# A change to a kernel

A Trainium2 kernel in raw Bass. Each change is traced through the code before it is run; then its result is given, and at the end why.

## The inputs

From the reference program:

~~~python
D_MODEL = 1024
BATCH = 1
SEQ = 512
DEPTH = 2
DEC_BATCH = 8
DEC_SEQ = 1
PAST_LEN = 4096
PAGE_SIZE = 128
N_META = 16
A_HEADS = 4
A_DK = 128
A_DV = 128
A_QK = A_HEADS * A_DK
A_VW = A_HEADS * A_DV
CONV_W = 4
CHUNK = 64
B_HEADS = 8
B_NOPE = 64
B_ROPE = 32
B_DV = 64
Q_RANK = 384
KV_RANK = 256
ROPE_BASE = 10000.0
Q_BLOCK = 128
ATTN_SCALE = (B_NOPE + B_ROPE) ** -0.5
D_FF = 2816
DN_ALPHA = (2 * DEPTH) ** 0.25
DN_BETA = (8 * DEPTH) ** -0.25
LN_EPS = 1e-5
RMS_EPS = 1e-6
IN_SIZES = (Q_RANK, KV_RANK, B_ROPE, 2 * A_QK, A_VW, A_VW, A_HEADS, A_HEADS, D_MODEL, D_MODEL)
N_IN = sum(IN_SIZES)
kernel_name = "hybrid_mlstm_mla_macaron_deepnorm_step"
F32 = jnp.float32
~~~

The reference program's inputs, by name, type and shape:

~~~text
x_prompt: float32 [1, 512, 1024]
x_sample: float32 [8, 1, 1024]
cache_ckv: float32 [2, 320, 128, 256]
cache_krope: float32 [2, 320, 128, 32]
page_table: int32 [8, 32]
state_C: float32 [2, 8, 4, 128, 128]
state_n: float32 [2, 8, 4, 128]
state_m: float32 [2, 8, 4]
state_conv: float32 [2, 8, 3, 1024]
meta: float32 [16, 1024]
w_in: float32 [2, 1024, 4776]
b_in: float32 [2, 4776]
conv_w: float32 [2, 4, 1024]
conv_b: float32 [2, 1024]
mh_g: float32 [2, 512]
q_norm_g: float32 [2, 384]
kv_norm_g: float32 [2, 256]
w_uq: float32 [2, 384, 8, 96]
w_uk: float32 [2, 256, 8, 64]
w_uv: float32 [2, 256, 8, 64]
w_pa: float32 [2, 512, 1024]
w_pb: float32 [2, 512, 1024]
w_o: float32 [2, 1024, 1024]
ffn1_up: float32 [2, 1024, 5632]
ffn1_down: float32 [2, 2816, 1024]
ffn2_up: float32 [2, 1024, 5632]
ffn2_down: float32 [2, 2816, 1024]
ln_g: float32 [2, 3, 1024]
ln_b: float32 [2, 3, 1024]
~~~

## The kernel

This version passes the check below. Parts that the changes do not touch are left out, as marked.

~~~python
from contextlib import ExitStack
import numpy as np
import concourse.bass as bass
from concourse import mybir
F32 = mybir.dt.float32
F32R = mybir.dt.float32r
BF16 = mybir.dt.bfloat16
I32 = mybir.dt.int32
ALU = mybir.AluOpType
ACT = mybir.ActivationFunctionType
AX = mybir.AxisListType
P = 128
D_MODEL, SEQ, DEPTH, DEC, PAST, PAGE = 1024, 512, 2, 8, 4096, 128
N_META, HA, DK, CONV_W = 16, 4, 128, 4
# ... lines 15 to 34 left out
PROJ = 6 + 3 * HA + 2 * HA
# ... lines 36 to 74 left out
        before, start = self.base, self.n
# ... lines 76 to 80 left out
def hybrid_decoder_program(nc, A, O):
    ctx = ExitStack()
    with ctx:
# ... lines 84 to 101 left out
        AUX = cursor[0]
# ... lines 103 to 121 left out
        ident = place("ident", [P, P], F32)
# ... lines 123 to 144 left out
        conv_in = place("conv_in", [DEC * 3, 2 * HA * DK], F32, AUX)
# ... lines 146 to 209 left out
        win = place("win", [P, 2 * HA, DEC, CONV_W], F32, at(o1))
# ... lines 211 to 270 left out
        ps = ctx.enter_context(nc.psum_tensor("ps", [P, 8, 512], F32))
# ... lines 272 to 295 left out
        waited = sem("waited")
# ... lines 297 to 304 left out
        st_loaded, convst_turned, convst_read, pre_zeroed = sems("st_loaded convst_turned convst_read pre_zeroed")
        proj_read, conv_done, conv_silu = sems("proj_read conv_done conv_silu")
        gate_f, gate_rows, gate_exp = sems("gate_f gate_rows gate_exp")
        turned, turned_read = sems("turned turned_read")
        ch_in, ch_dec, ch_we, ch_own, ch_mix, ch_out, ch_max, ch_rden, ch_abs, ch_done = sems(
            "ch_in ch_dec ch_we ch_own ch_mix ch_out ch_max ch_rden ch_abs ch_done")
# ... lines 311 to 335 left out
        def _(sp):
# ... lines 337 to 345 left out
            sp.dma_start(ident[:], A["ident"]).then_inc(x_loaded[0], 16)
# ... lines 347 to 387 left out
            with sp.Fori(0, DEPTH) as l:
# ... lines 389 to 417 left out
                sp.dma_start(conv_in[:, :], A["state_conv"][one].rearrange("o b j c -> (o b j) c")).then_inc(st_loaded, 16)
                sp.dma_start(n_in[:, :], A["state_n"][one].rearrange("o b h d -> (o b h) d")).then_inc(st_loaded, 16)
                sp.dma_start(m0[:, :], A["state_m"][one].rearrange("o b h -> h (o b)"), allow_slow_non_contiguous=True).then_inc(st_loaded, 16)
# ... lines 421 to 481 left out
        def _(pool):
# ... lines 483 to 505 left out
            with pool.Fori(0, DEPTH) as l:
                nc.gpsimd.tensor_copy(page_rows[:, :], page_base[:, :]).then_inc(idx_made, 1)
                pool.wait_ge(idx_made, l + 1)
                pool.sem_inc(waited, 1)
                nc.gpsimd.tensor_scalar(page_base[:, :], page_base[:, :], float(16 * N_POOL), None, ALU.add)
                pool.wait_ge(w_used, l * B_ALL + B_IN + 4)
                pool.sem_inc(waited, 1)
# ... lines 513 to 516 left out
                pool.sem_inc(waited, 1)
# ... lines 518 to 522 left out
                pool.sem_inc(waited, 1)
# ... lines 524 to 532 left out
                pool.sem_inc(waited, 1)
# ... lines 534 to 536 left out
                pool.sem_inc(waited, 1)
                load_unit(2)
                load_unit(3)
                for u in range(PAGE_BUFFERS, 2 * DEC):
                    pool.wait_ge(u_out, l * 4 * DEC + 2 * (u - PAGE_BUFFERS) + 2 + 4)
                    pool.sem_inc(waited, 1)
                    load_unit(u)
                pool.wait_ge(u_out, l * 4 * DEC + 2 * (2 * DEC - 1) + 4)
                pool.sem_inc(waited, 1)
                nc.gpsimd.dma_start(uv[:, :, :], A["w_uv"][one].rearrange("o (k p) h d -> p (o k) (h d)", p=P)).then_inc(ukv_loaded, 16)
                pool.wait_ge(u_out, l * 4 * DEC + 4 * DEC + 4)
                pool.sem_inc(waited, 1)
        @block.tensor
        def _(pe):
            mm, turn = nc.tensor.matmul, nc.tensor.transpose
# ... lines 552 to 559 left out
                    for n, (w, part) in enumerate(THREE):
                        for half in range(2):
                            ins = mm(ps[0:m, 2 * p + half, 0:HT], w[:, s, off + t_ * m:off + t_ * m + m],
                                     x[part][:, k0 + t_, half * HT:(half + 1) * HT],
                                     start=first and t_ == 0 and n == 0, stop=last and t_ == tiles - 1 and n == 2)
                return ins
            XX, HH, YY = (x_hi, x_lo), (h_hi, h_lo), (y_hi, y_lo)
            pe.sem_inc(w_used, SLOTS)
            pe.sem_inc(u_out, 4)
            for kt in range(KT):
                pe.wait_ge(x_loaded[kt // 4], 64 if kt // 4 else 80)
                if kt >= 4:
                    pe.wait_ge(xl_made, KT + kt - 3)
                col = (kt % 4) * 1024 + 72
                for c in range(NCH + 1):
                    n = CH if c < NCH else DEC
                    ins = turn(psf[:, col + c * CH:col + c * CH + n], xt[0:n, c, kt * P:(kt + 1) * P], ident[0:n, 0:n])
                ins.then_inc(tile_made, 1)
            pe.wait_ge(const_loaded, 16 * 5)
            def keep_warm(bank, count, first=0, cols=256):
                warm = ones[:, :].bitcast(BF16)
                for _ in range(count):
                    mm(ps[:, bank, first:first + cols], warm[:, 0:P], warm[:, 0:cols], start=True, stop=True, skip_group_check=True)
            def half(hf):
                return slice(hf * HT, (hf + 1) * HT)
            def mean(m, hf):
                pe.wait_ge(summed, m * 3 + hf + 2)
                for part in range(2):
                    ins = mm(ps[:, 4 + hf, 0:HT], ones[:, :], tmp[:, part, half(hf)], start=part == 0, stop=part == 1)
                ins.then_inc(mean_done, 1)
            def part_sums(m, hf):
                for nt in range(KT):
                    pe.wait_ge(squared, m * SUMS + hf * (KT + 1) + nt + 1)
                    j = nt % 4
                    ins = mm(ps[32 * j:32 * j + 32, 6 + hf, 0:HT], ones[:, 0:32], sq_t[:, nt, half(hf)], start=nt < 4, stop=nt >= 4, skip_group_check=True)
                ins.then_inc(var_acc, 1)
            def variance(m, hf):
                pe.wait_ge(squared, m * SUMS + (hf + 1) * (KT + 1))
                mm(ps[:, 6 + hf, 0:HT], ones[:, :], sq_t[:, 0, half(hf)], start=True, stop=True).then_inc(var_acc, 1)
            def piece(bank, k, tiles, x, hf, first, last, k0=0):
                for t_ in tiles:
                    for n, (w, part) in enumerate(THREE):
                        ins = mm(ps[:, bank, 0:HT], w[:, k % SLOTS, t_ * P:(t_ + 1) * P], x[part][:, k0 + t_, half(hf)],
                                 start=first and t_ == tiles[0] and n == 0, stop=last and t_ == tiles[-1] and n == 2)
                return ins
            def skewed(l, m, tiles):
                made = (m + 1) * X_TILES
                for hf in range(2):
# ... lines 608 to 613 stand in the diff
                            ins = piece(2 * p + hf, tiles[p][0][0], (kt,), XX, hf, kt == 0, kt == KT - 1)
                            if hf and kt == KT - 1:
                                ins.then_inc(w_used, 1)
                        if hf == 0 and kt == 5:
                            mean(m, 1)
                    for p in range(2, len(tiles)):
                        for n, (k, k0, parts) in enumerate(tiles[p]):
                            if hf == 0:
                                ready(l, k)
                            if hf == 0 and p == len(tiles) - 1 and n == len(tiles[p]) - 1:
                                part_sums(m, 1)
                                piece(2 * p, k, range(0, 2), XX, 0, n == 0, False, k0=k0)
                                variance(m, 1)
                                piece(2 * p, k, range(2, parts), XX, 0, False, True, k0=k0)
                                continue
                            ins = piece(2 * p + hf, k, range(parts), XX, hf, n == 0, n == len(tiles[p]) - 1, k0=k0)
                            if hf:
                                ins.then_inc(w_used, 1)
            def strassen(l, f, k_up):
                ff = l * 2 + f
                def group(r, bank, xs, k0, cols, i, par, first, opened=True):
                    k = k_up + 4 + par * GROUPS + r
                    ready(l, k, i, 2 * GROUPS)
                    if first and r in (Q2, Q3, Q1, A22):
                        pe.wait_ge(x_diff, ff * 8 + {Q2: 4, Q3: 5, Q1: 7, A22: 8}[r])
                    for kt in range(4):
                        for n, (w, part) in enumerate(THREE):
                            ins = mm(ps[:, bank, 0:HT], half_slot(w, r)[:, kt * P:(kt + 1) * P], xs[part][:, k0 + kt, cols],
                                     start=opened and kt == 0 and n == 0, stop=kt == 3 and n == 2, skip_group_check=True)
                    ins.then_inc(w_used, 1)
                def diff(n):
                    return (t_hi[:, n], t_lo[:, n])
                def pair_groups(i, par, first):
                    p = i * 2 + par
                    joined, read = ff * UP_JOINED + p * 7 + 2, ff * UP_READ + p * 3 + 2
                    b = 4 * par
                    if first:
                        pe.wait_ge(up_read, ff * UP_READ + par + 1)
                        pe.wait_ge(up_joined, ff * UP_JOINED + par + 1)
                    else:
                        pe.wait_ge(up_read, read - 6 + S_G1)
                    t1, t2 = half(0), half(1)
                    group(A11, b, XX, 0, t1, i, par, first)
                    if not first:
                        pe.wait_ge(up_joined, joined - 14 + S_U2)
                    group(Q2, b + 1, diff(1), 0, slice(0, HT), i, par, first)
                    if not first:
                        pe.wait_ge(up_joined, joined - 14 + S_C21)
                    group(Q3, b + 2, diff(2), 0, slice(0, HT), i, par, first)
# ... lines 663 to 676 left out
            def ffn(l, f, k_up, k_dn, x_needed):
# ... lines 678 to 687 left out
                def two_tiles(i):
                    for c, n in enumerate(DOWN_TILES):
                        for nt in range(2):
                            ready(l, k_dn + 12 * i + 2 * c + nt)
                        for t_ in range(n):
                            if i == 0:
                                pe.wait_ge(hl_made, l * 44 + f * FT + 8 * c + t_ + 1 + 2)
                            for nt in range(2):
                                s = (k_dn + 2 * c + nt) % SLOTS
                                for m_, (w, part) in enumerate(THREE):
                                    for hf in range(2):
                                        ins = mm(ps[:, 2 * nt + hf, 0:HT], w[:, s, t_ * P:(t_ + 1) * P], HH[part][:, 8 * c + t_, half(hf)],
                                                 start=c == t_ == m_ == 0, stop=c == 2 and t_ == n - 1 and m_ == 2)
                                if t_ == n - 1:
                                    ins.then_inc(w_used, 1)
                        if i == c == 0:
                            pe.wait_ge(up_joined, (ff + 1) * UP_JOINED)
                            if f == 0:
                                pe.wait_ge(prm_loaded, (l + 1) * 13 * 16)
                                turn(ps[:, 6, 0:R_LNG], prm_rows[:, :], ident[0:R_LNG, 0:R_LNG])
                                turn(ps[:, 6, R_LNG:R_END], prm_rows2[:, :], ident[0:R_END - R_LNG, 0:R_END - R_LNG]).then_inc(prm_turned, 1)
                def one_tile(nt):
                    for c, n in enumerate(DOWN_TILES):
                        k = k_dn + 3 * nt + c
                        ready(l, k)
                        product(DOWN_BANKS[nt], k, n, P, HH, c == 0, c == 2, k0=8 * c).then_inc(w_used, 1)
                two_tiles(0)
                one_tile(2)
                if f == 0:
                    pe.wait_ge(prm_ready, l + 1)
                one_tile(3)
                pe.wait_ge(res_done, l * 24 + f * 16 + 2 + 2)
                two_tiles(1)
                pe.wait_ge(res_done, l * 24 + f * 16 + 3 + 2)
                one_tile(6)
                m = l * 3 + 2 * f
                pe.wait_ge(res_done, l * 24 + f * 16 + KT)
                k = k_dn + 3 * (KT - 1)
                for c, n in enumerate((8, 8, 6)):
                    ready(l, k + c)
                    ins = piece(2, k + c, range(n), HH, 0, c == 0, c == 2, k0=8 * c)
                ins.then_inc(tile_made, 1)
                piece(3, k, range(0, 3), HH, 1, True, False)
                mean(m, 0)
                piece(3, k, range(3, 8), HH, 1, False, False).then_inc(w_used, 1)
                piece(3, k + 1, range(8), HH, 1, False, False, k0=8).then_inc(w_used, 1)
                piece(3, k + 2, range(0, 2), HH, 1, False, False, k0=16)
                part_sums(m, 0)
                piece(3, k + 2, range(2, 4), HH, 1, False, False, k0=16)
# ... lines 737 to 749 stand in the diff
                b = 4 + c % 4
                if c >= 4:
                    pe.wait_ge(kv_read, l * 7 + c - 3)
                for r in range(2):
                    turn(ps[0:n, b, r * P:(r + 1) * P], ckv[:, r, sl], ident[:, :])
                turn(ps[0:n, b, KV_RANK:KV_RANK + ROPE], misc[64:96, sl], ident[64:96, 64:96]).then_inc(kv_turned, 1)
            def mlstm(l):
                pe.wait_ge(proj_read, l * PROJ + 18 + 4)
                for c in range(NCH + 1):
                    n = CH if c < NCH else DEC
                    for h in range(HA):
                        ins = turn(ps[0:n, c, h * P:(h + 1) * P], v_fm[:, h, c * CH:c * CH + n], ident[:, :])
                    ins.then_inc(turned, 1)
                for g in range(2):
                    if g == 1:
                        pe.wait_ge(turned_read, l * 9 + 1)
                    for i in range(4):
                        ins = turn(ps[0:3 + DEC, (7 + g) % 8, i * P:(i + 1) * P], pre[:, 4 * g + i, NP_TOK:NP_TOK + 3 + DEC], ident[:, :])
                    ins.then_inc(turned, 1)
                def gate_part(t_, half, first, last):
                    k = B_QK + 3 * HA + t_
                    if first == 0:
                        if half == 0:
                            ready(l, k)
                        pe.wait_ge(proj_read, l * PROJ + 18 + 2 * t_ + half + 4)
                    for kt in range(first, last):
                        for n, (w, part) in enumerate(THREE):
                            ins = mm(ps[:, 3, 0:HT], w[:, k % SLOTS, kt * P:(kt + 1) * P], XX[part][:, kt, half * HT:(half + 1) * HT],
                                     start=kt == 0 and n == 0, stop=kt == KT - 1 and n == 2)
                    if last == KT:
                        ins.then_inc(w_used if half else tile_made, 1)
                pe.wait_ge(turned_read, l * 9 + 4)
                gate_part(0, 0, 0, KT)
                pe.wait_ge(conv_silu, l * 9 + 9)
                pe.wait_ge(gate_exp, l * 3 + 3)
                pe.wait_ge(turned_read, l * 9 + 9)
                def chunk_in(c):
                    sl = slice(c * CH, (c + 1) * CH)
                    mm(ps[0:CH, 0, 0:HA * CH], row_a[:, sl], ident[0:HA, 0:HA].unsqueeze(2).to_broadcast([HA, HA, CH]), start=True, stop=False)
                    for h in range(HA):
                        mm(ps[0:CH, 0, h * CH:(h + 1) * CH], ident[0:HA, h:h + 1].to_broadcast([HA, CH]), row_p[:, sl], start=False, stop=False)
                    mm(ps[0:CH, 0, 0:HA * CH], ident_b[:, :], mask_b[:, :].unsqueeze(1).to_broadcast([CH, HA, CH]), start=False, stop=True).then_inc(ch_in, 1)
                    for h in range(HA):
                        mm(ps[0:CH, 1, h * CH:(h + 1) * CH], qk[:, HA + h, sl], qk[:, h, sl], start=True, stop=True)
                    for h in range(HA):
                        ins = turn(ps[0:CH, 6, h * P:(h + 1) * P], qk[:, HA + h, sl], ident[:, :])
                    ins.then_inc(ch_in, 1)
                    if c:
                        pe.wait_ge(ch_we, (l * NCH + c) * 2)
                    chunk_we(c, 0)
                def chunk_we(c, part):
                    for h in range(HA):
                        ins = mm(ps[:, 2, h * CH:(h + 1) * CH], ident[0:HA, h:h + 1].to_broadcast([HA, P]), row_we[:, part, c * CH:(c + 1) * CH], start=True, stop=True)
                    ins.then_inc(ch_in, 1)
                def state_bank(h):
                    return ps[:, 7, h * (DK + 2):(h + 1) * (DK + 2)] if h < HA - 1 else ps[:, 4, HA * CH:HA * CH + DK + 2]
                chunk_in(0)
                gate_part(0, 1, 0, KT)
                for c in range(NCH):
                    sm_c, wk_c = (s_m, s_m2)[c % 2], (w_k, w_k2)[c % 2]
                    pe.wait_ge(ch_own, l * NCH + c + 1)
                    pe.wait_ge(ch_we, (l * NCH + c) * 2 + 1)
                    chunk_we(c, 1)
                    if c + 1 < NCH:
                        chunk_in(c + 1)
                    gate_part(1 + c // 2, c % 2, 0, KT)
                    if c:
                        pe.wait_ge(ch_done, l * NCH + c)
                    mm(ps[:, 5, 0:HA * CH], ones[0:CH, :], sm_c[:, :, :], start=True, stop=False, skip_group_check=True)
                    for h in range(HA):
                        mm(state_bank(h), wk_c[:, h, :], v_tok[:, c, h, :], start=True, stop=True, skip_group_check=True)
                    for h in range(HA):
                        mm(ps[:, 4, h * CH:(h + 1) * CH], v_tok[:, c, h, 0:DK], sm_c[:, h, :], start=True, stop=False, skip_group_check=True)
                        if h == 0:
# ... lines 824 to 829 stand in the diff
                    mm(ps[:, 0, h * 24:h * 24 + 16], one_h, row_we[:, :, NP_TOK:TOK], start=True, stop=True)
# ... lines 831 to 836 stand in the diff
                for b in range(DEC + 1):
                    if b < DEC:
                        if b >= 2:
                            pe.wait_ge(c_new, l * DEC + b - 1)
                        row_b = ident_r[:, b:b + 1].to_broadcast([DEC, P])
# ... lines 842 to 847 stand in the diff
                            ins = mm(ps[:, 7, h * DEC + b - 1:h * DEC + b], c_smp[:, (b - 1) % 4, h, :], qk[:, h, NP_TOK + b - 1:NP_TOK + b], start=True, stop=True)
                        ins.then_inc(c_read, 1)
                pe.wait_ge(smp_h, l + 1)
                pe.wait_ge(n_rows_made, l * 2 + 2)
                for h in range(HA):
                    if h >= 2:
                        pe.wait_ge(hn_cent, l * HA + h - 1)
                    for half in range(2):
                        ins = mm(ps[:, 2 * (h % 2) + half, 0:HT], ones[:, :], qk[:, h, half * HT:(half + 1) * HT], start=True, stop=True)
                    ins.then_inc(hn_mean, 1)
                for h in range(HA):
                    pe.wait_ge(hn_sq, l * HA + h + 1)
                    if h >= 2:
                        pe.wait_ge(hn_std, l * HA + h - 1)
                    for half in range(2):
# ... lines 863 to 868 stand in the diff
                    for half in range(2):
                        ins = mm(ps[:, 2 * (i // 3) + half, 0:HT], ones[:, :], sq_h[:, i % 4, half * HT:(half + 1) * HT], start=i in (0, 3), stop=i in (2, 4))
                    ins.then_inc(rms_sum, 1)
# ... lines 872 to 878 stand in the diff
                    turn_kv(l, c)
                pe.wait_ge(rms_lo, l * 5 + 5)
                pe.wait_ge(kv_read, l * 7 + 7)
                pe.wait_ge(kr_copied, l + 1)
                pe.sem_inc(waited, 1)
                def turn_out(n):
                    pe.wait_ge(a_norm, n)
                    for q in range(NCH):
                        col = 4 * 512 + 72 + q * CH
                        ins = turn(psf[:, col:col + CH], o_tok[:, q, :, :], ident[0:CH, 0:CH])
                    ins.then_inc(a_turned, 1)
                def head_pair(i, first):
                    at48 = l * 48 + i * 12
                    pe.wait_ge(a_exp, at48 + 1)
                    def rotate(j):
                        pe.wait_ge(qkv_read, l * 16 + i * 4 + j + 1)
                        for half in range(2):
                            ins = mm(ps[0:QK_DIM, 2 * j + half, 0:HT], rot_m[:, :], q_c[:, j, half * HT:(half + 1) * HT], start=True, stop=True)
                        ins.then_inc(q_rot, 1)
                    for j in range(4):
                        ready(l, B_PAIR + j, i, 4)
                        if j < 2:
                            product(j, B_PAIR + j, 3, QK_DIM, (cq_hi, cq_lo), True, True).then_inc(w_used, 1)
                            if j == 1:
                                rotate(0)
                            continue
                        if j == 2:
                            pe.wait_ge(a_tread, at48 + 1)
                            if not first:
                                turn_out(l * 4 + i)
                        else:
                            pe.wait_ge(a_olo, l * 4 + i + 1)
                        product(5 - j, B_PAIR + j, 2, P, (kvn_hi, kvn_lo), True, True).then_inc(w_used, 1)
                        if j == 2:
                            rotate(1)
                    def score(n):
                        hh, q = divmod(n, NCH)
                        if n == 1:
                            pe.wait_ge(q_roped, l * 8 + i * 2 + 2)
                        if n >= 2:
                            pe.wait_ge(a_exp, at48 + n - 1 + 1)
                        col = (n % 2) * 1024 + (72 if q == NCH - 1 else 0)
                        lhs = q_c[:, hh, q * CH:(q + 1) * CH]
                        if q == NCH - 1:
                            mm(psf[0:CH, col:col + q * CH], lhs, k_c[:, hh, 0:q * CH], start=True, stop=True)
                            mm(psf[0:CH, col + q * CH:col + (q + 1) * CH], lhs, k_c[:, hh, q * CH:(q + 1) * CH], start=True, stop=False, skip_group_check=True)
                        else:
                            mm(psf[0:CH, col:col + (q + 1) * CH], lhs, k_c[:, hh, 0:(q + 1) * CH], start=True, stop=False, skip_group_check=True)
                        mm(psf[0:CH, col + q * CH:col + (q + 1) * CH], mask_b[:, :], ident_b[:, :], start=False, stop=True, skip_group_check=True).then_inc(a_score, 1)
                    def turn_probs(n):
# ... lines 929 to 934 left out
                        for kt in range(q + 1):
                            ins = turn(psf[0:CH, col + kt * CH:col + (kt + 1) * CH], prob[:, n % 2, kt * CH:(kt + 1) * CH], ident[0:CH, 0:CH])
# ... lines 937 to 950 left out
                    keep_warm(7, 4)
                    pe.wait_ge(qkv_read, l * 16 + i * 4 + 4)
                    for c in range(NCH):
                        ins = turn(ps[0:CH, 6 + c // 4, (c % 4) * P:(c % 4 + 1) * P], v_p[:, c * CH:(c + 1) * CH], ident[:, :])
                    ins.then_inc(v_turned, 1)
                    score(1)
                    keep_warm(4, 12)
# ... lines 958 to 968 left out
            def mla_samples(l):
                pe.wait_ge(ukv_loaded, l * 32 + 16)
                pe.wait_ge(a_olo, l * 4 + 4 + 1)
                pe.sem_inc(waited, 1)
                for h in range(HB):
                    for r in range(2):
                        ins = turn(ps[0:NOPE, h // 2, (h % 2) * KV_RANK + r * P:(h % 2) * KV_RANK + (r + 1) * P], uk[:, r, h * NOPE:(h + 1) * NOPE], ident[:, :])
                ins.then_inc(uk_turned, 1)
                keep_warm(6, 22)
# ... lines 978 to 982 left out
                def turn_q(l, i, h2, q, b):
# ... lines 984 to 986 left out
                    for r in range(2):
                        for j in range(4):
                            o = (4 * q + j) * KV_RANK + r * P
                            ins = turn(ps[:, 2 * (q % 2) + r, j * P:(j + 1) * P], page_buffer(b)[0][:, o:o + P], ident[:, :])
# ... lines 991 to 1007 left out
                def turn_p(n):
                    pe.wait_ge(u_exp, n + 1 + 1)
                    pe.wait_ge(u_tread, n + 1)
                    for q in range(4):
                        ins = turn(ps[:, 7, q * P:(q + 1) * P], prob_u[:, q, :], ident[:, :])
# ... lines 1013 to 1023 left out
                def sequence(l, i, round_, s_, first):
                    for h2 in range(2):
# ... lines 1026 to 1029 left out
                        for half in range(2):
                            if before or half:
                                pe.wait_ge(kr_read, n * 2 + half)
                            for q in (2 * half, 2 * half + 1):
                                ins = turn(ps[:, 4, q * P:(q + 1) * P], page_buffer(b)[1][:, q * P:(q + 1) * P], ident[:, :])
# ... lines 1035 to 1059 left out
                        mm(ps[0:32, 6, b:b + 1], q_lat[:, r, b, :], ckv[:, r, NP_TOK + b:NP_TOK + b + 1], start=r == 0, stop=False)
                    ins = mm(ps[0:32, 6, b:b + 1], q_z[0:QK_DIM, b, 2, :], misc[:, NP_TOK + b:NP_TOK + b + 1], start=False, stop=True)
                ins.then_inc(j_score, 1)
                for part in range(2):
                    turn(ps[0:DEC, 7, part * P:(part + 1) * P], unit_nm[:, :, part], ident[:, :])
                    turn(ps[0:DEC, 7, (2 + part) * P:(3 + part) * P], unit_l[:, :, part], ident[:, :])
                pe.wait_ge(j_sread, l + 1)
                pe.sem_inc(waited, 1)
                turn(ps[0:DEC, 6, 64:96], j_sn[:, :], ident[0:32, 0:32]).then_inc(j_turned, 1)
                ready(l, B_MRG)
                product(0, B_MRG, KT, P, XX, True, True).then_inc(w_used, 1)
                ready(l, B_MRG + 1)
                def gate_b(n):
                    return product(1, B_MRG + 1, 2, P, XX, n == 0, n == 3, k0=2 * n, off=2 * n * P)
                pe.wait_ge(j_weights, l + 1)
                pe.sem_inc(waited, 1)
                for part in range(2):
                    ins = turn(ps[:, 4, part * DEC:(part + 1) * DEC], j_m[:, part, :], ident[0:DEC, 0:DEC])
                ins.then_inc(j_back, 1)
                gate_b(0)
                pe.wait_ge(j_selected, l + 1)
                pe.wait_ge(u_oread, l * 16 + 16 + 1)
                for g in range(2):
                    cols = slice(g * KV_RANK, (g + 1) * KV_RANK)
                    mm(ps[:, 5, cols], j_new[:, 4 * g:4 * g + 4, :], new_rows[:, 0:KV_RANK], start=True, stop=False, skip_group_check=True)
                    for part in range(2):
                        for j in range(4):
                            ins = mm(ps[32 * j:32 * j + 32, 5, cols], j_sel[:, 4 * g + j, part, :], unit_o[:, 4 * g + j, part, :],
                                     start=False, stop=part == 1, skip_group_check=True)
                ins.then_inc(j_joined, 1)
                gate_b(1)
                pe.wait_ge(j_oread, l * 3 + 1)
                for r in range(2):
                    for g in range(2):
                        ins = turn(ps[:, 4, (2 * r + g) * P:(2 * r + g + 1) * P], j_rows[:, g, r, :], ident[:, :])
                ins.then_inc(j_joined, 1)
                gate_b(2)
                pe.wait_ge(j_oread, l * 3 + 2)
                pe.wait_ge(ukv_loaded, l * 32 + 32)
                for h in range(HB):
                    for r in range(2):
                        ins = mm(ps[(h % 2) * DV:(h % 2 + 1) * DV, 5, (h // 2) * DEC:(h // 2 + 1) * DEC], uv[:, r, h * DV:(h + 1) * DV], o_lat[:, r, h, :],
                                 start=r == 0, stop=r == 1)
                ins.then_inc(j_joined, 1)
                gate_b(3).then_inc(w_used, 1)
            with pe.Fori(0, DEPTH) as l:
                ffn(l, 0, B_UP1, B_DN1, l * 3 * X_TILES + X_TILES)
                skewed(l, l * 3, [[(B_IN, 0, KT)], [(B_IN + 1, 0, KT)], [(B_IN + 2, 0, 4), (B_IN + 3, 4, 4)]])
                for tile, parts in enumerate((((0, 0, 8, P),), ((1, 0, 8, P),), ((2, 0, 4, P), (3, 4, 4, P)), ((4, 0, 8, P),), ((5, 0, 8, P),),
# ... lines 1109 to 1127 stand in the diff
                mlstm(l)
                mla_prompt(l)
                mla_samples(l)
                pe.wait_ge(hal_made, l * HA + HA)
                pe.wait_ge(j_lo, l + 1)
                pe.sem_inc(waited, 1)
                for j, x in ((2, (ha_hi, ha_lo)), (3, (ob_hi, ob_lo))):
                    ready(l, B_MRG + j)
                    product(j, B_MRG + j, 4, P, x, True, True).then_inc(w_used, 1)
                with pe.Fori(1, KT) as i:
                    for j, (free, tiles, x) in enumerate(((g_sig, KT, XX), (g_sig, KT, XX), (g_mul, 4, (ha_hi, ha_lo)), (g_mul, 4, (ob_hi, ob_lo)))):
                        pe.wait_ge(free, l * 16 + i * 2 + (j % 2) + 1)
                        ready(l, B_MRG + j, i, 4)
                        product(j, B_MRG + j, tiles, P, x, True, True).then_inc(w_used, 1)
                pe.wait_ge(g_sig, l * 16 + 16 + 2)
                pe.wait_ge(g_mul, l * 16 + 16 + 2)
                pe.sem_inc(waited, 1)
                for j in range(KT - 2):
                    pe.wait_ge(res_done, l * 24 + 8 + j + 1)
                    ready(l, B_WO + j)
                    product(j % 2, B_WO + j, KT, P, YY, True, True, x_all=l * 8 + 8 if j == 0 else None, made=yl_made).then_inc(w_used, 1)
                for j in (KT - 2, KT - 1):
                    pe.wait_ge(res_done, l * 24 + 8 + j + 1)
                    ready(l, B_WO + j)
                    ins = piece(2 * (j % 2), B_WO + j, range(KT), YY, 0, True, True)
                ins.then_inc(tile_made, 1)
                piece(1, B_WO + KT - 2, range(0, 4), YY, 1, True, False)
                mean(l * 3 + 1, 0)
                piece(1, B_WO + KT - 2, range(4, KT), YY, 1, False, True).then_inc(w_used, 1)
                piece(3, B_WO + KT - 1, range(0, 6), YY, 1, True, False)
                part_sums(l * 3 + 1, 0)
                piece(3, B_WO + KT - 1, range(6, KT), YY, 1, False, True).then_inc(w_used, 1)
                variance(l * 3 + 1, 0)
                ffn(l, 1, B_UP2, B_DN2, None)
            for chunks in (range(4), range(4, NCH + 1)):
                for kt in range(KT):
                    pe.wait_ge(affined, KT + DEPTH * 3 * X_TILES + kt + 1)
                    for c in chunks:
                        n = CH if c < NCH else DEC
                        if c >= 4 and kt == 0:
                            pe.wait_ge(out_read, c - 3)
                        ins = turn(ps[0:n, 2 * (c % 4) + kt // 4, (kt % 4) * P:(kt % 4 + 1) * P], res[:, kt, c * CH:c * CH + n], ident[:, :])
                        if kt == KT - 1:
                            ins.then_inc(out_turned, 1)
        @block.scalar
        def _(act):
            f = nc.scalar.activation
            step = Steps(act, act_step)
# ... lines 1176 to 1185 left out
            for s_, n in ((proj_read, 4), (a_exp, 1), (pg_read_l, 2),
                          (u_exp, 1), (u_tread, 1), (u_oread, 1), (g_sig, 2)):
                act.sem_inc(s_, n)
            for kt in range(KT):
                col = (kt % 4) * 1024 + 72
                act.wait_ge(tile_made, kt + 1)
                if kt == 0:
                    f(ident_r[:, :], ident[0:DEC, 0:DEC], ACT.Copy)
# ... lines 1194 to 1276 left out
                    act.wait_ge(up_joined, ff * UP_JOINED + (t_ + 1 if t_ < 2 else 2 + 7 * (t_ - 1 if t_ < FT - 4 else PAIRS)))
                    f(h_hi[:, t_, :], h[:, t_, :], ACT.Copy).then_inc(hh_made, 1)
                def down_hi(j):
                    k = k_dn + j
                    act.wait_ge(raw_loaded[k % SLOTS], l * (16 * SLOT_DMAS[k % SLOTS]) + 16 * dmas_through(k))
                    f(w_hi[:, k % SLOTS, :], w_raw[:, k % SLOTS, :], ACT.Copy).then_inc(hi_made, 1)
                with act.Fori(0, PAIRS // 2 - 1) as i:
                    for par in range(2):
                        pair_act(i, par)
                i = PAIRS // 2 - 1
                pair_act(i, 0)
                p = PAIRS - 1
                upper(0)
                group_done(A11, i, 1)
                f(outs[:, O_M1, :], ps[:, 4, 0:HT], ACT.Copy).then_inc(up_read, 1)
                upper(1)
                group_done(Q2, i, 1)
                down_hi(0)
                group_done(Q1, i, 1)
                down_hi(1)
                upper(2)
                upper(3)
                group_done(A12, i, 1)
                f(outs[:, O_G1, :], ps[:, 4, 0:HT], ACT.Silu).then_inc(up_read, 1)
                for t_ in range(4, 8):
                    upper(t_)
                group_done(A22, i, 1)
                down_hi(2)
                act.wait_ge(up_joined, ff * UP_JOINED + p * 7 + 2 + S_C12)
                f(outs[:, O_C12, :], outs[:, O_C12, :], ACT.Silu).then_inc(up_read, 1)
                group_done(Q4, i, 1)
                down_hi(3)
                for t_ in range(8, FT):
                    upper(t_)
                if f_ == 0:
                    act.wait_ge(prm_turned, l + 1)
                    f(prm[:, :], ps[:, 6, 0:R_END], ACT.Copy).then_inc(prm_ready, 1)
                tables(EXP_LN)
                for j in range(3 * (KT - 1)):
                    hi(l, k_dn + j + 4)
                norm(l, 2 * f_, k_dn + 3 * KT)
            def conv_out_silu(l, i):
                act.wait_ge(conv_done, l * 9 + i + 1)
                f(qk[:, i, 0:NP_TOK], conv_acc[:, i % 2, :], ACT.Silu, bias=prm[:, R_CONVB + i:R_CONVB + i + 1]).then_inc(conv_silu, 1)
            def in_projection(l):
                for tile, (blocks, dst, bias) in enumerate((
                        ((0,), cq[:, 0, :], prm[:, 0:1]), ((1,), cq[:, 1, :], prm[:, 1:2]), ((2, 3), cq[:, 2, :], prm[:, 2:3]),
                        ((4,), ckv[:, 0, :], prm[:, 3:4]), ((5,), ckv[:, 1, :], prm[:, 4:5]), ((6, 7), misc[:, :], misc_b[:, :]))):
                    for k in blocks:
# ... lines 1326 to 1334 stand in the diff
                step.then(f(row_we[:, 0, :], row_we[:, 0, :], ACT.Exp, scale=-1.0))
                f(row_we[:, 0, :], row_we[:, 0, :], ACT.Ln, bias=ones[0:HA, 0:1]).then_inc(gate_f, 1)
                act.wait_ge(pre_zeroed, l + 1)
                for t_ in range(3 * HA):
                    if t_ == 3:
                        tables(SILU)
                    hi(l, B_QK + t_ + 4)
                    used(l, B_QK + t_)
                    bias = prm[:, R_QK + t_:R_QK + t_ + 1]
                    dst = two(pre[:, t_, 3:3 + TOK]) if t_ < 8 else two(v_fm[:, t_ % 4, :])
                    f(dst, pair((6 + t_) % 4), ACT.Identity, bias=bias).then_inc(proj_read, 1)
                    if 3 <= t_ < 11:
                        conv_out_silu(l, t_ - 3)
                act.wait_ge(conv_done, l * 9 + 9)
                f(qk[:, :, NP_TOK:TOK], conv_s[:, :, :], ACT.Silu).then_inc(conv_silu, 1)
                tables(EXP_LN)
            def mlstm(l):
                act.wait_ge(gate_rows, l + 1)
                f(row_we[:, 0, :], row_we[:, 0, :], ACT.Exp).then_inc(gate_exp, 1)
                f(row_we[:, 1, :], row_we[:, 1, :], ACT.Exp, scale=-1.0).then_inc(gate_exp, 1)
                f(row_a[:, NP_TOK:TOK], row_a[:, NP_TOK:TOK], ACT.Exp, bias=log_dk[0:HA, 0:1]).then_inc(gate_exp, 1)
                for c in range(NCH + 1):
                    act.wait_ge(turned, l * 9 + c + 1)
                    n = CH if c < NCH else DEC
                    src = ps[0:n, c, :].rearrange("p (h d) -> p h d", h=HA)
                    if c == NCH:
                        f(v_hi[:, :, :], src, ACT.Copy)
                    f(v_tok[:, c, :, 0:DK] if c < NCH else v_smp[:, :, :], src, ACT.Copy).then_inc(turned_read, 1)
                for g in range(2):
                    act.wait_ge(turned, l * 9 + 8 + g)
                    f(conv_out[:, g * 512:(g + 1) * 512], ps[0:3 + DEC, (7 + g) % 8, :], ACT.Copy).then_inc(turned_read, 1)
                def gate_out(t_, half):
                    if half:
                        used(l, B_QK + 3 * HA + t_)
                    else:
                        act.wait_ge(tile_made, KT + l * HALF_TILES + 1 + t_ + 1)
                    f(og[:, t_, half * HT:(half + 1) * HT], ps[:, 3, 0:HT], ACT.Identity,
                      bias=prm[:, R_QK + 3 * HA + t_:R_QK + 3 * HA + t_ + 1]).then_inc(proj_read, 1)
                def chunk_weights(c, part):
                    act.wait_ge(ch_in, (l * NCH + c) * 4 + 3 + part)
                    we = (we_bc, we_bc2)[c % 2]
                    f(we[:, :, part, :], ps[:, 2, 0:HA * CH].rearrange("p (h t) -> p h t", h=HA), ACT.Copy).then_inc(ch_we, 1)
                def chunk_act(c):
                    act.wait_ge(ch_in, (l * NCH + c) * 4 + 1)
                    f(dec_m[:, :, :], ps[0:CH, 0, 0:HA * CH].rearrange("p (h t) -> p h t", h=HA), ACT.Exp, bias=log_dk[0:CH, 0:1]).then_inc(ch_dec, 1)
                    chunk_weights(c, 0)
                gate_out(0, 0)
                chunk_act(0)
                gate_out(0, 1)
# ... lines 1384 to 1581 left out
        def _(dve):
# ... lines 1583 to 1590 left out
            for s_, n in ((lo_made, SLOTS), (res_done, 2), (hl_made, 2), (pg_read_v, 2), (a_tread, 1), (a_olo, 1), (g_mul, 2), (xl_made, KT)):
                dve.sem_inc(s_, n)
# ... lines 1593 to 1682 left out
            def ffn(l, f_, k_up, k_dn):
# ... lines 1684 to 1811 left out
                if f_ == 0:
                    dve.wait_ge(prm_turned, l + 1)
                    dve.sem_inc(waited, 1)
# ... lines 1815 to 1863 left out
            def conv(l, i):
                dve.wait_ge(proj_read, l * PROJ + 6 + i + 1 + 4)
# ... lines 1866 to 1875 left out
            def conv_samples(l):
                dve.wait_ge(convst_read, l + 1)
                step.then(v.tensor_copy(win[:, :, :, 3], pre[:, :, 3 + NP_TOK:3 + TOK]))
                def tap(j):
                    return prm[:, R_CONVW + 8 * j:R_CONVW + 8 * j + 8].unsqueeze(2).to_broadcast([P, 2 * HA, DEC])
                step.then(v.tensor_tensor(conv_s[:, :, :], win[:, :, :, 0], tap(0), ALU.mult))
                for j in range(1, CONV_W):
                    step.then(v.tensor_tensor(conv_t[:, :, :], win[:, :, :, j], tap(j), ALU.mult))
# ... lines 1884 to 2020 left out
            def mla_samples(l):
# ... lines 2022 to 2028 left out
                dve.sem_inc(waited, 1)
# ... lines 2030 to 2062 left out
                v.tensor_tensor(j_new[:, :, :], ident[0:DEC, 0:DEC].unsqueeze(2).to_broadcast([DEC, DEC, 32]),
# ... lines 2064 to 2123 left out
def shape_constants():
# ... lines 2125 to 2137 left out
    return {"ident": np.eye(P, dtype=np.float32), "ones": np.ones((P, P), np.float32), "cos": cos, "sin": sin,
# ... lines 2139 to 2156 left out
~~~

## The check

Each version is built for the chip and then run in the instruction-level simulator with its race detector on. The run must end, and the outputs must be finite and agree with the reference within bounds. A version can fail by a data race, a semaphore race, a deadlock, NaN or inf, wrong values, a read of memory that it has not written, or a refusal by the build. The simulator fills memory that was never written with NaN and refuses most reads of bytes that still belong to an earlier tile.

## Change 1, to the kernel above

~~~diff
--- before.py
+++ after.py
@@ -608,6 +608,7 @@
                     if hf == 0:
                         ready(l, tiles[0][0][0])
                         ready(l, tiles[1][0][0])
+                    keep_warm(hf, 14)
                     for kt in range(KT):
                         pe.wait_ge(xl_made, made + hf * KT + kt + 1)
                         for p in range(2):
@@ -737,13 +738,13 @@
                 variance(m, 0)
                 piece(3, k + 2, range(4, 6), HH, 1, False, True, k0=16).then_inc(w_used, 1)
                 if f:
-                    keep_warm(0, 12)
+                    keep_warm(0, 36)
                     mean(m, 1)
-                    keep_warm(0, 20)
+                    keep_warm(0, 40)
                     part_sums(m, 1)
                     keep_warm(0, 4)
                     variance(m, 1)
-                    keep_warm(0, 20)
+                    keep_warm(0, 36)
             def turn_kv(l, c):
                 n = CH if c < NCH else DEC
                 sl = slice(c * CH, c * CH + n)
@@ -824,6 +825,7 @@
                             pe.wait_ge(ch_mix, l * NCH + c + 1)
                         mm(ps[:, 4, h * CH:(h + 1) * CH], c_st[:, h, 0:DK], q_w[:, h, :], start=False, stop=True, skip_group_check=True)
                     mm(ps[:, 5, 0:HA * CH], ones[:, :], q_wn[:, :, :], start=False, stop=True, skip_group_check=True).then_inc(ch_out, 1)
+                keep_warm(2, 26)
                 pe.wait_ge(ch_done, l * NCH + NCH)
                 for h in range(HA):
                     one_h = ident[0:HA, h:h + 1].to_broadcast([HA, P])
@@ -831,6 +833,7 @@
                     mm(ps[:, 0, h * 24 + 16:h * 24 + 24], one_h, row_a[:, NP_TOK:TOK], start=True, stop=True)
                 turn(ps[:, 1, 0:DEC * HA], n_in[:, :], ident[0:DEC * HA, 0:DEC * HA])
                 turn(ps[0:HA, 4, 0:P], c_st[:, :, DK], ident[:, :]).then_inc(smp_bc_made, 1)
+                keep_warm(2, 10)
                 pe.wait_ge(n_made, l + 1)
                 mm(ps[:, 2, 0:HA * DEC], ones[:, :], q_n[:, :, :], start=True, stop=True).then_inc(n_den, 1)
                 turn(ps[0:DEC * HA, 3, 0:P], n_bh[:, :, :], ident[:, :]).then_inc(n_den, 1)
@@ -842,6 +845,8 @@
                         mm(ps[:, 5 + b % 2, :], row_b, v_hi[:, :, :], start=True, stop=False)
                         mm(ps[:, 5 + b % 2, :], row_b, v_lo[:, :, :], start=False, stop=True).then_inc(c_vb, 1)
                         keep_warm(1, 12, 256)
+                    if b == DEC:
+                        keep_warm(1, 8, 256)
                     if b:
                         pe.wait_ge(c_new, l * DEC + b)
                         for h in range(HA):
@@ -863,6 +868,7 @@
                         ins = mm(ps[:, 4 + 2 * (h % 2) + half, 0:HT], ones[:, :], sq_h[:, h, half * HT:(half + 1) * HT], start=True, stop=True)
                     ins.then_inc(hn_var, 1)
             def mla_prompt(l):
+                keep_warm(0, 48)
                 pe.wait_ge(hal_made, l * HA + HA)
                 for i in range(5):
                     pe.wait_ge(rms_sq, l * 5 + i + 1)
@@ -872,7 +878,7 @@
                 for half in range(2):
                     ins = mm(ps[0:QK_DIM, 4 + half, 0:HT], rot_m[:, :], misc[:, half * HT:(half + 1) * HT], start=True, stop=True)
                 ins.then_inc(kr_rot, 1)
-                keep_warm(6, 20)
+                keep_warm(6, 40)
                 pe.wait_ge(rms_norm, l * 5 + 5)
                 pe.wait_ge(kr_done, l + 1)
                 for c in range(NCH + 1):
@@ -1109,19 +1115,20 @@
                                               ((6, 0, 4, QK_DIM), (7, 4, 4, QK_DIM)))):
                     if tile < 3:
                         continue
-                    if tile == 3:
-                        pe.wait_ge(st_loaded, (l + 1) * 48)
-                        pe.sem_inc(waited, 1)
-                        for i in range(2 * HA):
-                            ins = turn(ps[:, 7, i * 24:(i + 1) * 24], conv_in[:, i * P:(i + 1) * P], ident[0:24, 0:24])
-                        ins.then_inc(convst_turned, 1)
-                        pe.wait_ge(convst_read, l + 1)
                     pe.wait_ge(proj_read, l * PROJ + tile + 1)
                     for n, (k, k0, tiles, m_) in enumerate(parts):
                         ready(l, B_IN + k)
                         product(tile % 4, B_IN + k, tiles, m_, XX, n == 0, n == len(parts) - 1, k0=k0).then_inc(w_used, 1)
+                pe.wait_ge(st_loaded, (l + 1) * 48)
+                pe.wait_ge(proj_read, l * PROJ + 4 + 4)
+                pe.sem_inc(waited, 1)
+                for i in range(2 * HA):
+                    ins = turn(ps[:, 7, i * 24:(i + 1) * 24], conv_in[:, i * P:(i + 1) * P], ident[0:24, 0:24])
+                ins.then_inc(convst_turned, 1)
                 with pe.Fori(0, 3) as i:
                     for j in range(4):
+                        if j == 1:
+                            pe.wait_ge(convst_read, l + 1)
                         pe.wait_ge(proj_read, l * PROJ + i * 4 + 6 + j + 1)
                         ready(l, B_QK + j, i, 4)
                         product((6 + j) % 4, B_QK + j, KT, P, XX, True, True).then_inc(w_used, 1)
@@ -1326,9 +1333,8 @@
                         hi(l, B_IN + k + 4)
                     used(l, B_IN + blocks[-1])
                     f(two(dst), pair(tile % 4, QK_DIM if tile == 5 else P), ACT.Identity, bias=bias).then_inc(proj_read, 1)
-                    if tile == 2:
-                        act.wait_ge(convst_turned, l + 1)
-                        f(win[:, :, :, 0:3], ps[:, 7, 0:192].rearrange("p (c b j) -> p c b j", c=2 * HA, j=3), ACT.Copy).then_inc(convst_read, 1)
+                act.wait_ge(convst_turned, l + 1)
+                f(win[:, :, :, 0:3], ps[:, 7, 0:192].rearrange("p (c b j) -> p c b j", c=2 * HA, j=3), ACT.Copy).then_inc(convst_read, 1)
                 act.wait_ge(proj_read, l * PROJ + 6 + 4)
                 f(row_p[:, :], misc[32:32 + HA, :], ACT.Copy).then_inc(gate_f, 1)
                 step.then(f(row_we[:, 0, :], misc[32:32 + HA, :], ACT.Abs))
~~~

### Trace

1. The hunks in order:
 - `skewed`: `keep_warm(hf, 14)` ahead of the `xl_made` waits, on PSUM banks 0 and 1.
 - End of `ffn`, f=1: larger counts on bank 0.
 - `mlstm`: `keep_warm(2, 26)` ahead of the final `ch_done` wait, on bank 2.
 - `mlstm`: `keep_warm(2, 10)` after `smp_bc_made`.
 - Sample loop: `keep_warm(1, 8, 256)` at b=DEC.
 - `mla_prompt`: `keep_warm(0, 48)` at entry; bank 6 count goes from 20 to 40.
 - PE projection: the `conv_in` transposes into bank 7 move from before tile 3 to after tile 5. A `proj_read` wait is new, and the `convst_read` wait moves to j==1 of the QK loop.
 - ACT: the `win` copy moves from after tile 2 to after tile 5.

2. Operands of the new calls. `keep_warm` multiplies `ones` bitcast to BF16 into 256 fp32 columns with start=True. `ones` is covered by `pe.wait_ge(const_loaded, 16 * 5)` at the start. Each output is 1 KiB, inside one bank, and the form is already in use, so the operands are legal. The remaining question at each place is who still reads the bank or has an open group there. The Trainium skill's PSUM page says that a TensorE write beside a ScalarE or VectorE access of the same bank and quadrant collides, even on disjoint columns, and that `first_mm` clears bits over the whole bank.

3. `skewed`, hf=0, bank 0. In the call after ffn 1, the last readers follow down tiles 4 and 5, which `two_tiles(1)` puts in banks 0-3. Before tile 7, PE waits for `res_done >= l*24 + f*16 + KT`. With the initial 2 and KT=8, that is six tiles read, namely 0 to 5. Tile 6 waits only for three tiles to be read, which matches reuse of tile 2's banks rather than banks 0 and 1. Tile 7 uses banks 2 and 3, means use 4 and 5, sums use 6 and 7. Bank 0 is free there.

4. `skewed`, hf=1, bank 1. In the call after ffn 1, the hf=0 pass writes banks 0, 2 and 4 through `piece(2 * p + hf, ...)`, plus 5 and 7 through `mean` and `part_sums`. Bank 1 has no open group, and its first real piece has kt==0 with start=True. This closes.

5. The `ffn` counts grow from 12, 20, 20 to 36, 40, 36 on bank 0. Tile 4 has been read by step 3, and no new bank is involved.

6. Convolution state on PE. Tile 3 uses pair 3, banks 6 and 7. Is bank 7 free when the moved transposes write it? `pe.wait_ge(proj_read, l * PROJ + 4 + 4)` with the initial 4 means that tiles 0 to 3 have been copied by ACT. It is free. QK j=0 uses pair 2, banks 4 and 5; j=1 uses pair 3 and now waits for `convst_read >= l + 1`. For i=1 and i=2 that wait is already met. For l=1 it demands 2, which the second layer's copy supplies.

7. Can that cycle? ACT reaches the `win` copy after tile 5's `used(...)`, which PE has issued before the transposes. PE's transposes need `st_loaded` and tile 3 read, both earlier on the other side. The weights for QK j=0 were converted by `hi(l, B_IN + k + 4)` in the tile loop. There is no cycle. DVE reads `win` behind `dve.wait_ge(convst_read, l + 1)`. `conv_in` sits at AUX and `win` at an overlay; which tensors share those bytes, and when they are written, is left out.

8. `keep_warm(2, 26)`. NCH first: `turned` is waited to l*9+8 and l*9+9 after NCH+1 increments, so NCH+1=7 and NCH=6. The writer of bank 2 in the loop is `chunk_we`, into `ps[:, 2, ...]`. Its reader is ACT's `chunk_weights`, `f(we[:, :, part, :], ps[:, 2, ...]).then_inc(ch_we, 1)`. PE guards each reuse: `ch_we >= (l*NCH + c)*2` before part 0, and `+ 1` before part 1.

9. First trip, l=0, c=0: PE waits for ch_we ≥ 1 and writes part 1; `chunk_in(1)` waits for ch_we ≥ 2 before part 0 of chunk 1. Middle trip, c=3: wait for 7, write part 1; `chunk_in(4)` waits for 8. Last trip, c=5: wait for 11, write part 1; `if c + 1 < NCH` is false, so no wait for 12 is issued. `keep_warm(2, 26)` then writes bank 2. Does anything else show that ACT has read part 1 of chunk 5?

10. The other PE waits of trip 5, after part 1 is written:
 - `gate_part(3, 1)` waits for proj_read ≥ 18+7+4=29, which is `gate_out(3, 0)`, paired with trip 4's gate. It does not prove a later ACT copy.
 - `ch_done >= 5` covers chunk 4 only.
 - `ch_mix >= 6` comes before the `q_w` products. Part 0 is `row_we[:, 0]`, the weight on the carried state. Part 1 is `ACT.Exp, scale=-1.0`, which fits the floor of the denominator applied after `ch_out`, at `ch_max`. The mixing then has no need of part 1.
 - `ch_done >= 6`, which would cover it because the finished chunk uses the floor, stands after the new call.
 The bodies that increment `ch_mix` and ACT's order inside the loop are left out, so an ordering through them cannot be excluded.

11. Between part 1 and the new call stand 24 gate matmuls and the chunk's own products, so ACT would normally have finished. That is time, not an order. On the printed lines nothing joins ACT's read of bank 2 to these TensorE writes.

12. `keep_warm(2, 10)` stands after the `ch_done` wait and before `n_den` writes bank 2, on the same queue. The bank 1 call at b=DEC follows the same use of bank 1 at b<DEC. Both close.

13. `keep_warm(0, 48)`. Bank 0 last held the mean of head 2. The variance of head 3 waits for `hn_sq >= l*HA + 4`. Squares are taken of centred values, so head 3, and head 2 before it, has been centred and bank 0 read. The first RMS product restarts with i=0. The bank 6 count uses the same bank at the same point.

14. Weighing. The moved convolution block is ordered by its `proj_read` and `convst_read` waits. The first suspect met is `keep_warm(2, 26)`: the final `ch_we` value of 12 is not waited for, and the wait that implies it comes one line later. The forecast is a PSUM race on bank 2 between PE and ACT, unless the unprinted `ch_mix` chain already includes part 1.

Verdict before the run: it fails with a data race (chance of passing: 42 in 100).

### Result

The version failed with a data race.

~~~text
PsumBankConflict: PSUM bank conflict (core 0): PE WRITE(ps) and the earlier Activation READ(ps) both use PSUM bank 2, partitions 0-31, and nothing orders them: the earlier instruction is Activation instruction #413 and engine PE is only synchronized with Activation instructions through #412.
Prior Instruction I-12004 : ACT Activation wait:S[ch_in]>=R[Activation_tmp_12001] out=[dt.float32@we_bc2_130_set+88:[[704, 128], [176, 4], [1, 88]]] in=[dt.float32@ps_set+1024:[[4096, 128], [1, 352]], 0, 1, 0] func=ActivationFunctionType.Copy  update:S[ch_we]++1
Current Instruction I-5111 :  PE Matmult out=[dt.float32@ps_set+1024:[[4096, 128], [1, 256]]] in=[dt.bfloat16@ones_68_set:[[256, 128], [1, 256]], dt.bfloat16@ones_68_set:[[256, 128], [1, 128]]] start_tensor_calc=True stop_tensor_calc=True tile_size=(128, 128) tile_position=(0, 0) 
~~~

## Trying a fix

Step 9 found it: the earlier Activation READ fills `we_bc2` from bank 2, chunk 5's part 1, instruction #413; PE is synchronized only through #412 when `keep_warm(2, 26)` writes. Waiting for that read's `ch_we` increment orders the banks and keeps the filler ahead of `ch_done`.

~~~diff
--- before.py
+++ after.py
@@ -826,4 +826,5 @@
                         mm(ps[:, 4, h * CH:(h + 1) * CH], c_st[:, h, 0:DK], q_w[:, h, :], start=False, stop=True, skip_group_check=True)
                     mm(ps[:, 5, 0:HA * CH], ones[:, :], q_wn[:, :, :], start=False, stop=True, skip_group_check=True).then_inc(ch_out, 1)
+                pe.wait_ge(ch_we, (l + 1) * NCH * 2)
                 keep_warm(2, 26)
                 pe.wait_ge(ch_done, l * NCH + NCH)
~~~

The wait asks for 12 in layer 0 and 24 in layer 1, the last `ch_we` increment of each layer, so the read has ended. The matching `ch_in` increment is already issued, and `ch_done` needs the same copy, so a new deadlock is unlikely. The main risk is a fault hidden behind this one: the head 2 reader before `keep_warm(0, 48)`, or the left-out overlay beneath `win`. The other bank reuses trace to printed waits. Chance of passing: 84 in 100.

The patched version passed the check.

The run confirms that awaiting the last `ch_we` count cures the race in the simulator; the patched version was not run on a chip. The added wait orders only what bank 2 needs and keeps the counts, but the filler can no longer run beside ACT's copy. That `ch_done` needs this copy is a guess at left-out lines, as is the forecast's head 2 reader. The forecast's sentence that the other bank reuses trace to printed waits says too much: the values of `DOWN_BANKS` and the readers of several of these banks are left out. The other hunks were not tested alone, and the printed lines show no further place to mend.

## Why change 1 failed

By the Trainium skill's PSUM page, a TensorE write and a ScalarE read in one bank and quadrant must be ordered. Before the change the next printed write to bank 2 was the `n_den` matmul, behind the `ch_done` and `n_made` waits. By that page a chip raises `PSUM_COLLISION` when the two accesses coincide, and the reader mostly gets wrong data; here the bytes can be overwritten too (not run).

The trace in hindsight. Step 9 decided it. Step 8 gives the `ch_we` wait before part 0 without its condition: `if c:` skips it for chunk 0, where no earlier chunk of that layer has used the bank. This has no effect on the finding. The other counts recompute: NCH = 6, `proj_read` 29, 24 gate matmuls. The result settles step 10's doubt: the unprinted `ch_mix` chain does not cover the copy. Its account of where part 1 is used, and step 12's reliance on `ch_done` covering it, were inferences from left-out lines. Steps 3, 7 and 13 also lean on left-out lines. The trace names no second fault, and the pass of the patched version shows none behind the first.

To carry over. When filler matmuls are put after a software-pipelined loop, check the last trip: a wait for the reader of that PSUM bank that lives in the next trip's prologue is skipped there, so look for another wait before the filler.
